# Banded attention phase (`prompt_band`): GpSimd scales prompt-tile softmax rows before the transposes; reciprocals and waits rearranged

A Trainium2 kernel in raw Bass, reviewed for correctness before it was run.

## The reference

~~~python
import jax, jax.numpy as jnp
from jax import lax
import numpy as np
D_MODEL = 1024
BATCH = 1
SEQ = 2048
DEPTH = 2
DEC_BATCH = 8
DEC_SEQ = 16
PAST_LEN = 128
CHUNK = 64
N_PAST_CHUNKS = 8
PAST_BAND = N_PAST_CHUNKS * CHUNK
BAND = (N_PAST_CHUNKS + 1) * CHUNK
MIX_WIDTH = 3 * D_MODEL // 4
X_WIDTH = D_MODEL // 4
D_INNER = MIX_WIDTH + X_WIDTH
HD_A = 64
H_A = MIX_WIDTH // HD_A
REL_CLIP = 128
DK_B = 128
DV_B = 128
H_B = MIX_WIDTH // DK_B
H_X = 4
HD_X = X_WIDTH // H_X
N_MEM = 256
N_MIXERS = 2
N_A = (DEPTH + 1) // 2
N_B = DEPTH // 2
D_PROJ = 3 * MIX_WIDTH + X_WIDTH + D_INNER
EPS = 1e-6
NEG = -1e30
F32 = jnp.float32
kernel_name = 'hybrid_streaming_encoder_step'
def rmsnorm(x, g):
    x32 = x.astype(F32)
    y = x32 * lax.rsqrt(jnp.mean(x32 * x32, axis=-1, keepdims=True) + EPS)
    return (y * g.astype(F32)).astype(x.dtype)
def heads(t, h, d):
    return t.reshape(*t.shape[:-1], h, d)
def rel_bias_lookup(table, dist):
    idx = jnp.clip(dist, -REL_CLIP, REL_CLIP) + REL_CLIP
    return table[:, idx].astype(F32)
def band_attn_prompt(q, k, v, table):
    b, t = q.shape[:2]
    nc = t // CHUNK
    qc = q.reshape(b, nc, CHUNK, H_A, HD_A)
    pad = ((0, 0), (N_PAST_CHUNKS, 0), (0, 0), (0, 0), (0, 0))
    kp = jnp.pad(k.reshape(b, nc, CHUNK, H_A, HD_A), pad)
    vp = jnp.pad(v.reshape(b, nc, CHUNK, H_A, HD_A), pad)
    kb = jnp.concatenate([kp[:, j:j + nc] for j in range(N_PAST_CHUNKS + 1)], axis=2)
    vb = jnp.concatenate([vp[:, j:j + nc] for j in range(N_PAST_CHUNKS + 1)], axis=2)
    s = jnp.einsum('bcqhd,bckhd->bchqk', qc, kb).astype(F32) * (HD_A ** -0.5)
    dist = PAST_BAND + jnp.arange(CHUNK)[:, None] - jnp.arange(BAND)[None, :]
    s = s + rel_bias_lookup(table, dist)
    valid = (jnp.arange(BAND) // CHUNK)[None, :] >= (N_PAST_CHUNKS - jnp.arange(nc))[:, None]
    s = jnp.where(valid[None, :, None, None, :], s, NEG)
    p = jax.nn.softmax(s, axis=-1).astype(v.dtype)
    o = jnp.einsum('bchqk,bckhd->bcqhd', p, vb)
    return o.reshape(b, t, MIX_WIDTH)
def band_attn_sample(q, k, v, k_cache, v_cache, table):
    b, s_len = q.shape[:2]
    L = k_cache.shape[1]
    kk = jnp.concatenate([k_cache.astype(k.dtype), k], axis=1)
    vv = jnp.concatenate([v_cache.astype(v.dtype), v], axis=1)
    s = jnp.einsum('bqhd,bkhd->bhqk', q, kk).astype(F32) * (HD_A ** -0.5)
    dist = L + jnp.arange(s_len)[:, None] - jnp.arange(L + s_len)[None, :]
    s = s + rel_bias_lookup(table, dist)
    p = jax.nn.softmax(s, axis=-1).astype(v.dtype)
    o = jnp.einsum('bhqk,bkhd->bqhd', p, vv)
    return o.reshape(b, s_len, MIX_WIDTH)
def hgrn2_inputs(a, b, c, lb):
    q = heads(a, H_B, DK_B).astype(F32)
    z = heads(b, H_B, DK_B).astype(F32)
    i = heads(c, H_B, DV_B).astype(F32)
    lbh = lb.reshape(H_B, DK_B)
    log_f = jnp.logaddexp(jnp.log(lbh), jnp.log1p(-lbh) + jax.nn.log_sigmoid(z))
    k = (1.0 - lbh) * jax.nn.sigmoid(-z)
    return q, k, i, log_f
def hgrn2_block(S, q, k, i, log_f):
    t = q.shape[1]
    A = jnp.cumsum(log_f, axis=1)
    causal = jnp.tril(jnp.ones((t, t), dtype=bool))
    diff = A[:, :, None] - A[:, None, :]
    decay = jnp.exp(jnp.where(causal[None, :, :, None, None], diff, -jnp.inf))
    attn = jnp.einsum('bthk,btshk,bshk->bhts', q, decay, k)
    o = jnp.einsum('bhts,bshv->bthv', attn, i) + jnp.einsum('bthk,bhkv->bthv', q * jnp.exp(A), S)
    a_last = A[:, -1]
    S_new = jnp.exp(a_last)[..., None] * S + jnp.einsum('bshk,bshv->bhkv', k * jnp.exp(a_last[:, None] - A), i)
    return S_new, o
def hgrn2_prompt(q, k, i, log_f):
    b, t = q.shape[:2]
    nb = t // CHUNK
    def to_blocks(u):
        return u.reshape(b, nb, CHUNK, *u.shape[2:]).swapaxes(0, 1)
    S0 = jnp.zeros((b, H_B, DK_B, DV_B), F32)
    S, o = lax.scan(lambda S, xs: hgrn2_block(S, *xs), S0,
                    (to_blocks(q), to_blocks(k), to_blocks(i), to_blocks(log_f)))
    return S, o.swapaxes(0, 1).reshape(b, t, H_B, DV_B)
def hgrn2_out(o, g, dtype):
    o = rmsnorm(o, g.reshape(H_B, DV_B))
    return o.reshape(*o.shape[:-2], MIX_WIDTH).astype(dtype)
def mem_kv(mem, g, w):
    kv = rmsnorm(mem, g) @ w
    return heads(kv[..., :X_WIDTH], H_X, HD_X), heads(kv[..., X_WIDTH:], H_X, HD_X)
def cross_attn(q, mk, mv):
    s = jnp.einsum('bthd,bmhd->bhtm', q, mk.astype(q.dtype)).astype(F32) * (HD_X ** -0.5)
    p = jax.nn.softmax(s, axis=-1).astype(q.dtype)
    o = jnp.einsum('bhtm,bmhd->bthd', p, mv.astype(q.dtype))
    return o.reshape(*o.shape[:-2], X_WIDTH)
def in_proj(x, g, w):
    p = rmsnorm(x, g) @ w
    m = MIX_WIDTH
    return (p[..., :m], p[..., m:2 * m], p[..., 2 * m:3 * m],
            heads(p[..., 3 * m:3 * m + X_WIDTH], H_X, HD_X), p[..., 3 * m + X_WIDTH:])
def out_proj(x, mix_o, xq, mk, mv, gate, w):
    y = jnp.concatenate([mix_o, cross_attn(xq, mk, mv)], axis=-1) * jax.nn.silu(gate)
    return x + y @ w
def setup_inputs(seed: int = 0) -> dict:
    key = jax.random.key(seed)
    ks = jax.random.split(key, 18)
    band_len = min(PAST_BAND, PAST_LEN)
    def nrm(k, shape, s=1.0):
        return s * jax.random.normal(k, shape, F32)
    return {
        'x_prompt': nrm(ks[0], (BATCH, SEQ, D_MODEL)),
        'x_sample': nrm(ks[1], (DEC_BATCH, DEC_SEQ, D_MODEL)),
        'cache_a_k': nrm(ks[2], (N_A, DEC_BATCH, band_len, H_A, HD_A)),
        'cache_a_v': nrm(ks[3], (N_A, DEC_BATCH, band_len, H_A, HD_A)),
        'state_b': nrm(ks[4], (N_B, DEC_BATCH, H_B, DK_B, DV_B), 0.3),
        'cache_mem_k': nrm(ks[5], (DEPTH, DEC_BATCH, N_MEM, H_X, HD_X)),
        'cache_mem_v': nrm(ks[6], (DEPTH, DEC_BATCH, N_MEM, H_X, HD_X)),
        'mem_prompt': nrm(ks[7], (BATCH, N_MEM, D_MODEL)),
        'ln_g': 1.0 + nrm(ks[8], (DEPTH, D_MODEL), 0.02),
        'w_in': nrm(ks[9], (DEPTH, D_MODEL, D_PROJ), D_MODEL ** -0.5),
        'w_out': nrm(ks[10], (DEPTH, D_INNER, D_MODEL), D_INNER ** -0.5),
        'rel_bias_table': nrm(ks[11], (N_A, H_A, 2 * REL_CLIP + 1), 0.5),
        'lower_bounds': nrm(ks[12], (N_B, MIX_WIDTH)),
        'hgrn_norm_g': 1.0 + nrm(ks[13], (N_B, MIX_WIDTH), 0.02),
        'mem_norm_g': 1.0 + nrm(ks[14], (DEPTH, D_MODEL), 0.02),
        'w_mem_kv': nrm(ks[15], (DEPTH, D_MODEL, 2 * X_WIDTH), D_MODEL ** -0.5),
        'final_g': 1.0 + nrm(ks[16], (D_MODEL,), 0.02),
    }
def reference(x_prompt, x_sample, cache_a_k, cache_a_v, state_b, cache_mem_k, cache_mem_v, mem_prompt,
              ln_g, w_in, w_out, rel_bias_table, lower_bounds, hgrn_norm_g, mem_norm_g, w_mem_kv, final_g):
    lb_all = jnp.cumsum(jax.nn.softmax(lower_bounds.astype(F32), axis=0), axis=0)
    lb_all = lb_all - lb_all[:1]
    xp, xs = x_prompt, x_sample
    ak_p, av_p, sb_p, mk_pl, mv_pl, ak_s, av_s, sb_s = [], [], [], [], [], [], [], []
    for l in range(DEPTH):
        j = l // N_MIXERS
        mk_p, mv_p = mem_kv(mem_prompt, mem_norm_g[l], w_mem_kv[l])
        a_p, b_p, c_p, xq_p, g_p = in_proj(xp, ln_g[l], w_in[l])
        a_s, b_s, c_s, xq_s, g_s = in_proj(xs, ln_g[l], w_in[l])
        if l % N_MIXERS == 0:
            k_p, v_p = heads(b_p, H_A, HD_A), heads(c_p, H_A, HD_A)
            o_p = band_attn_prompt(heads(a_p, H_A, HD_A), k_p, v_p, rel_bias_table[j])
            k_s, v_s = heads(b_s, H_A, HD_A), heads(c_s, H_A, HD_A)
            o_s = band_attn_sample(heads(a_s, H_A, HD_A), k_s, v_s, cache_a_k[j], cache_a_v[j], rel_bias_table[j])
            keep = min(PAST_BAND, k_p.shape[1])
            ak_p.append(k_p[:, -keep:])
            av_p.append(v_p[:, -keep:])
            ak_s.append(k_s)
            av_s.append(v_s)
        else:
            S_p, o = hgrn2_prompt(*hgrn2_inputs(a_p, b_p, c_p, lb_all[j]))
            o_p = hgrn2_out(o, hgrn_norm_g[j], xp.dtype)
            S_s, o = hgrn2_block(state_b[j].astype(F32), *hgrn2_inputs(a_s, b_s, c_s, lb_all[j]))
            o_s = hgrn2_out(o, hgrn_norm_g[j], xs.dtype)
            sb_p.append(S_p.astype(xp.dtype))
            sb_s.append(S_s.astype(state_b.dtype))
        xp = out_proj(xp, o_p, xq_p, mk_p, mv_p, g_p, w_out[l])
        xs = out_proj(xs, o_s, xq_s, cache_mem_k[l], cache_mem_v[l], g_s, w_out[l])
        mk_pl.append(mk_p)
        mv_pl.append(mv_p)
    y_prompt = rmsnorm(xp, final_g)
    y_sample = rmsnorm(xs, final_g)
    return (y_prompt, y_sample, jnp.stack(ak_p), jnp.stack(av_p), jnp.stack(sb_p), jnp.stack(mk_pl), jnp.stack(mv_pl),
            jnp.stack(ak_s), jnp.stack(av_s), jnp.stack(sb_s))
_drawn_inputs = setup_inputs
def setup_inputs(seed=0):
    import zlib
    import numpy as np
    out = dict(_drawn_inputs(seed))
    spreads = {}
    factors = {'hgrn_norm_g': 6.024, 'mem_norm_g': 2.773, 'final_g': 2.858}
    for name, (base, spread) in spreads.items():
        noise = np.random.default_rng([zlib.crc32(name.encode()), seed]).standard_normal(out[name].shape)
        drawn = base * np.exp(spread * noise) if base else spread * noise
        out[name] = __import__('jax').numpy.asarray(drawn.astype(out[name].dtype))
    for name, factor in factors.items():
        out[name] = (out[name] * factor).astype(out[name].dtype)
    return out
~~~

## The kernel before

This version passed the check below.

Parts that the change does not touch are left out, as marked.

~~~python
from contextlib import ExitStack
import concourse.bass as bass
from concourse import mybir
F32 = mybir.dt.float32
F32R = mybir.dt.float32r
U32 = mybir.dt.uint32
ALU = mybir.AluOpType
ACT = mybir.ActivationFunctionType
AX_X = mybir.AxisListType.X
P = 128
D = 1024
KD = D // P
SEQ = 2048
NT = SEQ // P
TS = NT
NTOK = SEQ + P
SB, SL = 8, 16
MIX = 768
MG = MIX // P
HA, HD = 12, 64
HX = 4
NMEM = 256
XW = HX * HD
NG = (3 * MIX + XW + D) // P
CHUNK = 64
BAND = 640
CLIP = 128
EPS = 1e-6
DEPTH = 2
BIG = 1e30
GQ, GK, GV, GX, GG = 0, MG, 2 * MG, 3 * MG, 3 * MG + 2
HALF, SHALF = 2 * P, P // 2
PASSES, TERMS, WPAIRS = NT // 4, 7, NG // 2
STEPS = TERMS * WPAIRS
ORDER = [0, 1, 2] + list(range(GG // 2, NG // 2)) + list(range(3, GG // 2))
# ... lines 36 to 50 left out
BLOCKS = [(0, 512), (512, 512), (1024, 384), (1408, 384), (1792, 384)]
NBLK = len(BLOCKS)
# ... lines 53 to 70 left out
class Semaphores:
# ... lines 72 to 75 left out
    def __call__(self, name):
        self.held.append(self.ctx.enter_context(self.nc.semaphore(name)))
        return self.held[-1]
    def software(self, name):
        return self._software.enter_context(self.nc.semaphore(name))
# ... lines 81 to 112 left out
class Early:
    COUNT, TILES = 5, [TS, 0, 1, 2, 3]
# ... lines 115 to 144 left out
class Opening:
    RING = 5
    SWIDE = 2 * P + P
# ... lines 148 to 196 left out
class Sample:
    STEPS = 4
# ... lines 199 to 245 left out
class Halves:
    SLOTS = TERMS + 2
    SUMS = {0: ((0, 0), (1, 1), ALU.add), 2: ((1, 0), (0, 0), ALU.subtract), 4: ((0, 1), (1, 1), ALU.subtract),
            5: ((0, 0), (0, 1), ALU.add), 6: ((1, 0), (1, 1), ALU.add)}
    PLAIN = {1: (0, 0), 3: (1, 1)}
# ... lines 251 to 278 left out
    MADE = {0: {0: 1, 2: 2, 4: 3, 5: 4, 6: 5}, 1: {0: 1, 6: 2, 2: 3, 5: 4, 4: 5}}
# ... lines 280 to 295 left out
class Terms:
    SUMS = {0: ((0, 0), (1, 1), ALU.add), 1: ((1, 0), (1, 1), ALU.add), 3: ((0, 0), (0, 1), ALU.add),
            5: ((1, 0), (0, 0), ALU.subtract), 6: ((0, 1), (1, 1), ALU.subtract)}
    PLAIN = {2: (1, 1), 4: (0, 0)}
    ON_DVE, ON_POOL = (0, 1, 3), (5, 6)
# ... lines 301 to 385 left out
class Room:
    WIDE = 2 * (HALF + SHALF)
# ... lines 388 to 402 left out
def hybrid_encoder(nc, x_prompt, x_sample, cache_a_k, cache_a_v, state_b, cache_mem_k, cache_mem_v, mem_prompt,
# ... lines 404 to 407 left out
    with top, nc.allow_non_contiguous_dma(reason="channel vectors onto partitions, and the small bias table"):
        def dram(name, shape):
            return nc.dram_tensor(name, shape, F32, kind="Internal").ap()
        def sb_in(ctx):
            return lambda name, shape, dt=F32: ctx.enter_context(nc.sbuf_tensor(name, shape, dt))
        def sb_far_in(ctx):
            return lambda name, shape, dt=F32: ctx.enter_context(nc.sbuf_tensor(name, shape, dt, side="right"))
        def ps_in(ctx):
            return lambda name, shape, dt=F32: ctx.enter_context(nc.psum_tensor(name, shape, dt))
# ... lines 417 to 510 left out
def begin(nc, sem, sb_in, ps_in, v, x, w, x_of, keep):
# ... lines 512 to 514 left out
    RING, PIECES, PER = 5, 8, 2
    order = ["m0", "m1", TS, 0, 1, 2, 3]
    S_ALL = len(order)
    s_in = [sem(f"bg_in{i}") for i in range(S_ALL)]
    HELD = [0, 1, 2, 3, 0, 1, 0, 1]
# ... lines 520 to 531 left out
    LAST = S_ALL - 1
# ... lines 533 to 538 left out
    with ExitStack() as ctx:
# ... lines 540 to 548 left out
        TP = [[ps(f"bg_tp{i}{h}", [P, 512]) for h in range(2)] for i in range(2)]
        KV = [ps(f"bg_kv{i}", [P, 512]) for i in range(4)]
# ... lines 551 to 778 left out
def project(nc, l, sem, ps_in, v, x, w, x_of, proj, keep, room, early, samp, opening):
    ident, g_ln, neg_half = v["ident"], v["g_ln"], v["neg_half"]
    ALL, TILES = PASSES * STEPS, 4 * (PASSES - 1)
# ... lines 782 to 788 left out
    TURNS = [(0, 0), (1, 0), (2, 0), (0, 1), (3, 1), (4, 1), (3, 0), (4, 0), (1, 1), (2, 1)]
    ON_ACT = [(2, 0), (4, 1), (4, 0), (2, 1)]
    LOWS = {5: 1, 6: 3, 8: 0, 10: 2, 12: 4, 13: 5, 14: 6}
    if l:
        x.evacuated = 8
    RAWS, TURNED = x.evacuated, len(TURNS) * l
# ... lines 795 to 802 left out
    COUNT = {plain: 0, gate: 1, forget: 2}
# ... lines 804 to 815 left out
    NOUT, LATER = (3, 13) if l else (2, 11)
    def stored(q):
        return 16 * sum(1 + 2 * (i < WPAIRS) for i in range(q % NOUT, q + 1, NOUT))
    with ExitStack() as ctx:
# ... lines 820 to 834 left out
        TP = ps(f"pj{l}_tp", [P, 512])
        SPACE = [B76[:, 0], B76[:, 1], B1[:], B52[:, 1], B4[:], B52[:, 0], TP[:], B3[:]]
        BANK = [B1[:], B52[:, 1], B4[:], B52[:, 0], B3[:], B76[:, 1], B76[:, 0]]
# ... lines 838 to 1247 left out
class Next:
    MASKED, BLK = 6, P // 4
    ROWS, LATE_ROWS = (0, 1, 2, 3, 6, 7, 4, 5), (6, 7)
# ... lines 1251 to 1269 left out
    def load_gate(self, sp, proj, t):
        sp.dma_start(self.gate[:, 0:3], self.cols(proj, GG, 3, t)).then_inc(self.s_ldg, 16)
        sp.dma_start(self.gate[:, 4:7], self.cols(proj, GG + 3, 3, t)).then_inc(self.s_ldg, 16)
        sp.dma_start(self.gate[:, 3:KD:4], self.cols(proj, GG + MG, 2, t)).then_inc(self.s_ldg, 16)
def sample_mix(nc, sem, sb_in, sb_far_in, ps_in, v, o_s, woh, wol, wor, samp, ahead):
    ident, proj, seqmask, neg_half = v["ident"], v["proj"], v["seqmask"], v["neg_half"]
    l, LEVELS, QUADS, QR, H3 = 1, 5, 4, 32, MG // 2
    ROWS, PLAIN_ROWS = Next.ROWS, (4, 5)
# ... lines 1278 to 1287 left out
    with ExitStack() as ctx:
# ... lines 1289 to 1311 left out
        XA = ps("sm_X", [P, 4 * 512])
        X = [XA[:, 512 * i:512 * (i + 1)] for i in range(4)]
        TP = [ps(f"sm_TP{i}", [P, 512]) for i in range(2)]
        OB = ps("sm_OB", [P, 1024])
# ... lines 1316 to 1325 left out
        with nc.Block() as block:
# ... lines 1327 to 1348 left out
            def _(pool):
# ... lines 1350 to 1379 left out
                pool.wait_ge(s_ms, 1)
                nc.gpsimd.tensor_tensor(rs[:], ms[:], neg_half[:, 0:MG], ALU.pow).then_inc(s_rs, 1)
            def masked(i):
                return 3 + 3 * i
            @block.tensor
            def _(pe):
# ... lines 1386 to 1429 left out
                def turn(u):
                    pe.wait_ge(s_exp, u + 1)
                    if u >= 2:
                        pe.wait_ge(s_xp, u - 1)
# ... lines 1434 to 1459 left out
                def sums(h):
                    hs = slice(h * P, (h + 1) * P)
                    pe.wait_ge(s_kz, h + 1)
                    if h == 0:
                        pe.wait_ge(s_exp, HX)
                    wait(pe, s_new, h)
                    for b in range(SB):
# ... lines 1467 to 1513 left out
            def _(dve):
# ... lines 1515 to 1570 left out
                for h in range(MG):
                    if h + 2 < MG:
                        spread_queries(h + 2)
                    if h == MG - 1:
                        dve.wait_ge(s_sq, MG)
                        nc.vector.tensor_scalar(ms[:], ssq[:], 1.0 / P, EPS, ALU.mult, ALU.add).then_inc(s_ms, 1)
                        dve.wait_ge(s_exp, HX)
                        nc.vector.reciprocal(rx[:], tot[:]).then_inc(s_rx, 1)
                        dve.wait_ge(s_pv, HX)
                        dve.wait_ge(s_rx, 1)
# ... lines 1581 to 1586 left out
                    if h < 4:
                        weights_low(h)
                dve.wait_ge(s_rs, 1)
                for at, n in ((0, 4), (4, 2)):
                    cs = slice(at * P, (at + n) * P)
# ... lines 1592 to 1594 left out
            def _(act):
# ... lines 1596 to 1602 left out
                def exp(u):
                    act.wait_ge(s_mn, u + 1)
                    nc.scalar.activation(se[u][:], se[u][:], ACT.Exp, bias=mn[:, u:u + 1], scale=-1.0,
                                         accum_out=tot[:, u:u + 1]).then_inc(s_exp, 1)
                def probs(u):
                    act.wait_ge(s_xt, u + 1)
                    nc.scalar.copy(pt[u][:], TP[u % 2][:]).then_inc(s_xp, 1)
                def decay(h):
                    act.wait_ge(s_o, h + 1)
# ... lines 1612 to 1649 left out
def prompt_band(nc, l, sem, sb_in, sb_far_in, ps_in, v, early, opening):
    ident, proj, mem_kT, mem_v, seqmask = (v[n] for n in ("ident", "proj", "mem_kT", "mem_v", "seqmask"))
    PAIRS, RING, LOW = KD, Opening.RING, 3
    TILES = NT + 1
    U_ALL = TILES * PAIRS
    XP, QUADS, QR = HX // 2, 4, 32
    SWIDE = Opening.SWIDE
    FIRST = (6, 0, 7, 1, 2, 3, 4, 5)
    s_sc, s_min, s_exp, s_rs, s_tp, s_eva, s_evd, s_pv, s_gr = (
        sem(f"pb_{n}") for n in ("sc", "min", "exp", "rs", "tp", "eva", "evd", "pv", "gr"))
    s_tv, s_va, s_vd, s_y, s_yh, s_yl, s_op, s_xadd, s_bias, s_rb = (
        sem(f"pb_{n}") for n in ("tv", "va", "vd", "y", "yh", "yl", "op", "xadd", "bias", "rb"))
    s_kt, s_kea, s_ked, s_tk, s_tka, s_tkd, s_off, s_wl, s_wh = (
        sem(f"pb_{n}") for n in ("kt", "kea", "ked", "tk", "tka", "tkd", "off", "wl", "wh"))
    s_ldk, s_ldx = ([sem(f"pb_{n}{i}") for i in range(2)] for n in ("ldk", "ldx"))
    s_ldq, s_ldv, s_ldg = ([first, sem(f"pb_{n}1")] for n, first in (("ldq", opening.s_ldq), ("ldv", opening.s_ldv), ("ldg", opening.s_ldg)))
    s_raw = opening.s_raw + [sem(f"pb_raw{i}") for i in range(3, PAIRS)]
    s_val = opening.s_val + [sem(f"pb_val{i}") for i in range(3, PAIRS)]
    s_w = [sem(f"pb_w{k}") for k in range(KD)]
    s_pb1, s_pb2, s_vo = (sem(f"pb_{n}") for n in ("pb1", "pb2", "vo"))
    s_sb = opening.s_sb
    s_ko, s_last = early.s_ko, early.s_last
    s_stx = [sem.software(f"pb_stx{i}") for i in range(2)]
    with ExitStack() as ctx:
# ... lines 1674 to 1707 left out
        SC, TP = [six[:, 0], six[:, 1]], six[:, 2]
        OB = ps("pb_OB", [P, 512])
        OP = ps("pb_OP", [P, 512])
# ... lines 1711 to 1714 left out
        KEYS = [own, late, [opening.k2], [own[0]], [late[0]], [vspare[:, 0]], [own[0]], [late[0]]]
        VALS = [[vspare[:, 0], vspare[:, 1]], [vspare[:, 2], kspare], [opening.v2], [own[1]], [late[1]], [vspare[:, 1]],
                [vspare[:, 2]], [own[1]]]
        TURN = [OP[:], SC[0][:, 512:1024], SC[1][:, 512:1024]]
# ... lines 1719 to 1731 left out
        def group_of(T, p):
            return p if T else (p - XP) % KD
        def tiles_of(T, p):
            if T == 0:
                return 4 if p < XP else 3
# ... lines 1737 to 1745 left out
        def rounds_before(p):
            return sum(rounds(i) for i in range(p))
        def gate_loads(job):
            return 16 * (job // 2 + 1) + (16 if job % 2 == 0 else 0)
        def sum_of(job, half):
# ... lines 1751 to 1755 left out
        FROM = [[0, 1536], [896, 2432]]
# ... lines 1757 to 1766 left out
        with nc.Block() as block:
            @block.sync
            def _(sp):
# ... lines 1770 to 1778 left out
                def load_values(T):
                    wait(sp, s_tv, T)
                    sp.dma_start(tT[:], cols(GV, MG, T)).then_inc(s_ldv[T % 2], 16)
                def load_gate(job):
                    wait(sp, s_y, 2 * job - 2)
                    sp.dma_start(gt[job % 2][:], cols(GG, KD, job)).then_inc(s_ldg[job % 2], 16)
                def load_x(job):
                    wait(sp, s_stx[job % 2], 16 * (job // 2))
# ... lines 1787 to 1808 left out
                def store_values(T):
                    sp.wait_ge(s_va, T + 1)
                    sp.wait_ge(s_vd, T + 1)
                    if T == 0:
                        out = v["a_v_sample"][0].rearrange("b s h d -> (b s) (h d)")
# ... lines 1814 to 1877 left out
                for i in range(4):
                    sp.wait_ge(s_tka, i + 2)
                    sp.wait_ge(s_tkd, i + 2)
                    sp.dma_start(v["a_k_prompt"][0, 0, i * P:(i + 1) * P].rearrange("p h d -> p (h d)"),
                                 (pt[i][1][:] if i < 2 else q[i - 2][:].rearrange("p g n -> p (g n)"))).then_inc(s_ko, 16)
                sp.wait_ge(s_xadd, 2 * NT + 2)
                sp.dma_start(v["x_mid"][tile_of(NT)], xt[NT % 2][:]).then_inc(s_last, 16)
                sp.wait_ge(s_vo, 16 * 5)
            @block.gpsimd
            def _(pool):
                def store(job):
                    pool.wait_ge(s_xadd, 2 * job + 2)
                    pool.dma_start(v["x_mid"][tile_of(job)], xt[job % 2][:]).then_inc(s_stx[job % 2], 16)
                def spread(u):
                    at = 2 * (u % 2)
                    pool.wait_ge(s_rs, u + 1)
                    wait(pool, s_tp, 2 * u - 2)
                    nc.gpsimd.tensor_copy(rb[u % 2][:].rearrange("p (h n) -> p h n", n=HD),
                                          rs[:, at:at + 2].unsqueeze(2).to_broadcast([P, 2, HD])).then_inc(s_rb, 1)
                for u in range(U_ALL):
                    T, p = step(u)
                    n = tiles_of(T, p)
                    spread(u)
                    if p == 0:
                        pool.wait_ge(s_ldg[T % 2], gate_loads(T))
                    pool.wait_ge(s_evd, 2 * u + 2)
                    nc.gpsimd.tensor_tensor(gt[T % 2][:, p], gt[T % 2][:, p], pt[u % 2][1][:, n * P:(n + 1) * P], ALU.mult
                                            ).then_inc(s_gr, 1)
                    if T == 0 and p == 5:
                        pool.wait_ge(s_pb1, 16)
                        pool.wait_ge(s_gr, u + 1)
                        nc.gpsimd.memset(bias[0:64, :, BAND - CHUNK:], BIG).then_inc(s_bias, 1)
                        pool.wait_ge(s_bias, 1)
                    if T == 1 and p == MG:
                        pool.wait_ge(s_pb2, 16)
                        pool.wait_ge(s_gr, u + 1)
                        nc.gpsimd.memset(bias[64:P, :, 0:CHUNK], BIG).then_inc(s_bias, 1)
                        pool.wait_ge(s_bias, 2)
                    if T and p == PAIRS - 1:
                        store(T - 1)
                for t in range(early.COUNT):
                    early.root(nc, pool, t)
            @block.tensor
            def _(pe):
                def keys_turn(p, r):
                    n = rounds_before(p) + r
                    if r == 0:
                        pe.wait_ge(s_raw[p], 16 * len(KEYS[p]))
# ... lines 1926 to 1932 left out
                def scores_sample(u, p):
                    done = rounds_before(p + 1)
                    pe.wait_ge(s_kea, (done + 1) // 2)
                    pe.wait_ge(s_ked, done // 2)
                    wait(pe, s_min, 2 * u)
                    for qd in range(QUADS):
# ... lines 1939 to 1956 left out
                def scores(u):
# ... lines 1958 to 1967 left out
                    elif u > PAIRS + 1:
                        pe.wait_ge(s_eva, 2 * u - 1 - u % 2)
                        pe.wait_ge(s_evd, 2 * u - 1 - u % 2)
                        if p == 0:
                            pe.wait_ge(s_va, T + 1)
                            pe.wait_ge(s_vd, T + 1)
                    if is_cross(T, p):
                        for h in range(2):
# ... lines 1976 to 1981 left out
                    while at < n:
# ... lines 1983 to 1987 left out
                        for h in range(2):
# ... lines 1989 to 1992 left out
                            if done:
                                ins.then_inc(s_sc, done)
                        at += size
                def turn(u, h):
                    T, p = step(u)
                    n = tiles_of(T, p)
                    low = low_of(n)
                    done = 2 * u + h
                    to = turned_to(u, h)
                    pe.wait_ge(s_exp, done + 1)
                    if T == 0:
                        wait(pe, s_eva, done)
                        wait(pe, s_evd, done)
                    elif u % 2 == 0:
                        pe.wait_ge(s_exp if is_cross(T, p) else s_min, 2 * u + 3)
                    elif h == 0 and u % 2:
                        pe.wait_ge(s_eva, 2 * u - 1)
                        pe.wait_ge(s_evd, 2 * u - 1)
                    if u == 0 and h == 0:
                        pe.wait_ge(s_tka, 1)
                        pe.wait_ge(s_tkd, 1)
                    if T == 0 and p == MG + 1 and h == 0:
                        pe.wait_ge(s_va, 2)
                        pe.wait_ge(s_vd, 2)
                    for i in range(n):
                        at = i * P if i < low else 512 + (i - low) * P
                        ins = nc.tensor.transpose(to[:, at:at + P], se[u % 2][h][:, i * P:(i + 1) * P], ident[:])
                    if h:
                        pe.wait_ge(s_rb, u + 1)
                        at = 512 + (n - low) * P
                        ins = nc.tensor.transpose(to[:, at:at + P], rb[u % 2][:], ident[:])
                    ins.then_inc(s_tp, 1)
                def values_sample(p):
                    pt_of = pt[p % 2]
                    slot = p % 4 * P
                    pe.wait_ge(s_val[p], 16 * (len(VALS[p]) + (1 if p == 1 else 0)))
                    if p >= XP:
# ... lines 2030 to 2051 left out
                def values(u):
# ... lines 2053 to 2056 left out
                    if p % 4 == 0:
                        wait(pe, s_y, 2 * T + p // 4)
                    if T == 0:
                        values_sample(p).then_inc(s_pv, 1)
# ... lines 2061 to 2078 left out
                def turn_values(T):
                    pe.wait_ge(s_ldv[T % 2], 16 * (T // 2 + 1))
                    wait(pe, s_eva, 2 * (PAIRS * (T - 1) + MG + 1))
                    wait(pe, s_evd, 2 * (PAIRS * (T - 1) + MG + 1))
                    turn_six(TP if T < 2 else SC[1], lambda g: tT[:, g]).then_inc(s_tv, 1)
                def turn_keys(n, T):
                    slot = T % RING
                    if n == 0:
                        pe.wait_ge(s_ldk[0], 16)
                        pe.wait_ge(s_va, 1)
                        pe.wait_ge(s_vd, 1)
                    else:
                        pe.wait_ge(s_eva, 2 * U_ALL)
                        pe.wait_ge(s_evd, 2 * U_ALL)
                        pe.wait_ge(s_tka, n)
                        pe.wait_ge(s_tkd, n)
                    turn_six(TP, lambda g: kring[:, g, slot * P:(slot + 1) * P]).then_inc(s_tk, 1)
                def project(job, first, last):
                    for n in range(first, last):
                        c, part = divmod(n, 3)
                        half, k = divmod(c, KD)
                        if part == 0 and k == 0 and (job, half) != (NT, 1):
                            wait(pe, s_xadd, 2 * job + half)
                        if part == 0 and k % 4 == 0:
                            pe.wait_ge(s_yh, 2 * job + k // 4 + 1)
                        if part == 2 and k % 4 == 0:
                            pe.wait_ge(s_yl, 2 * job + k // 4 + 1)
                        if job == 0 and part == 0 and half == 0:
                            pe.wait_ge(s_wl, FIRST.index(group_of(0, k)) + 1)
# ... lines 2108 to 2111 left out
                        if k == KD - 1 and part == 2:
                            ins.then_inc(s_op, 1)
                for r in range(4):
                    keys_turn(0, r)
# ... lines 2116 to 2128 left out
                    turn(p, 1)
                    if p + 2 < PAIRS:
                        keys_turn(p + 2, 1)
                    if p == MG:
                        turn_values(1)
                    values(p)
                scores(PAIRS + 1)
                for u in range(PAIRS, U_ALL, 2):
                    T, p = step(u)
                    lead = 3 if p == 0 and T > 1 else 0
                    project(T - 1, 6 * p, 6 * p + lead)
                    turn(u, 0)
                    project(T - 1, 6 * p + lead, 6 * p + 3 + lead)
                    turn(u, 1)
                    project(T - 1, 6 * p + 3 + lead, 6 * p + 6 + lead)
                    turn(u + 1, 0)
                    project(T - 1, 6 * p + 6 + lead, 6 * p + 9)
                    if p == MG and T < NT:
                        turn_values(T + 1)
# ... lines 2148 to 2159 left out
            def _(dve):
                def low_min(u, h):
                    T, p = step(u)
                    at = 2 * (u % 2) + h
# ... lines 2164 to 2174 left out
                    else:
                        if p == 0 and h == 0 and T <= 2:
                            dve.wait_ge(s_bias, T)
                        add = bias[:, 2 * p + h, (RING - n) * P:]
                    nc.vector.tensor_tensor_reduce(se[u % 2][h][:, 0:n * P], scores_at(u, h, 0, n), add, 1.0, 3e38, ALU.add, ALU.min,
                                                   mn[:, at:at + 1]).then_inc(s_min, 1)
                def inverse(u):
                    at = 2 * (u % 2)
                    dve.wait_ge(s_exp, 2 * u + 2)
                    nc.vector.reciprocal(rs[:, at:at + 2], tot[:, at:at + 2]).then_inc(s_rs, 1)
                def high(u, h):
                    T, p = step(u)
                    n = tiles_of(T, p)
                    low = low_of(n)
                    dve.wait_ge(s_tp, 2 * u + h + 1)
                    if h:
                        wait(dve, s_gr, u - 1)
                    width = (n - low + h) * P
                    if width:
                        ins = nc.vector.tensor_copy(pt[u % 2][h][:, low * P:low * P + width], turned_to(u, h)[:, 512:512 + width])
                    else:
                        ins = nc.vector.memset(pt[u % 2][h][:, BAND:BAND + 1], 0.0)
                    ins.then_inc(s_evd, 1)
                def keys_high(p, r):
                    n = rounds_before(p) + r
                    dve.wait_ge(s_kt, n + 1)
                    if p < XP:
# ... lines 2202 to 2207 left out
                def values_high(T):
                    dve.wait_ge(s_tv, T + 1)
                    if T == RING:
                        dve.wait_ge(s_vo, 16)
                    nc.vector.tensor_copy(vring[:, T % RING, 384:MIX], (TP if T < 2 else SC[1])[:, 512:896]).then_inc(s_vd, 1)
                def keys_out_high(n, dst):
                    dve.wait_ge(s_tk, n + 1)
# ... lines 2215 to 2220 left out
                def gate(job, b):
                    wait(dve, s_op, 2 * job - 2)
                    if job == 0 and b == 0:
                        for i in range(2):
                            dve.wait_ge(opening.s_st[i], opening.stores[i])
                    nc.vector.tensor_tensor(y_of(y, job, b), OB[:], gt[job % 2][:, 4 * b:4 * b + 4].rearrange("p k n -> p (k n)"),
                                            ALU.mult).then_inc(s_y, 1)
                def low_part(job, b):
                    dve.wait_ge(s_yh, 2 * job + b + 1)
                    nc.vector.tensor_tensor(y_of(yl, job, b), y_of(y, job, b),
                                            yh[job % 2][:, 4 * b:4 * b + 4].bitcast(F32).rearrange("p k n -> p (k n)"),
                                            ALU.subtract).then_inc(s_yl, 1)
                def add(job, half):
                    dve.wait_ge(s_op, 2 * job + half + 1)
                    dve.wait_ge(s_ldx[job % 2], 16 * (job // 2 + 1))
                    cs = slice(half * 512, half * 512 + 512)
                    nc.vector.tensor_tensor(xt[job % 2][:, cs], xt[job % 2][:, cs], sum_of(job, half), ALU.add).then_inc(s_xadd, 1)
                link = Chain(dve, s_off)
                link(nc.vector.tensor_reduce(par[:], seqmask[:].rearrange("p (b two) -> p two b", two=2), AX_X, ALU.add))
# ... lines 2240 to 2249 left out
                for p in range(PAIRS):
# ... lines 2251 to 2260 left out
                        weights_low(chunk_of(p - 1))
                    if p % 4 == 3:
                        dve.wait_ge(s_pv, p + 1)
                        dve.wait_ge(s_gr, p + 1)
                        gate(0, p // 4)
                    if p == MG:
                        values_high(1)
                low_min(PAIRS + 1, 0)
                low_min(PAIRS + 1, 1)
                inverse(PAIRS)
                for u in range(PAIRS, U_ALL, 2):
                    T, p = step(u)
                    high(u, 0)
                    inverse(u + 1)
                    high(u, 1)
                    if u == PAIRS:
                        weights_low(5)
                    high(u + 1, 0)
                    if p == MG and T < NT:
                        values_high(T + 1)
                    if u == PAIRS:
                        weights_low(6)
                    high(u + 1, 1)
                    if p % 4 == 0:
                        low_part(T - 1 if p == 0 else T, 1 - p // 4)
                    else:
                        add(T - 1, p // 4)
                    if u + 2 < U_ALL:
                        for v in (u + 2, u + 3):
                            low_min(v, 0)
                            low_min(v, 1)
                        inverse(u + 2)
                    if u == PAIRS:
                        weights_low(7)
                    if p % 4 == 2:
                        dve.wait_ge(s_pv, u + 2)
                        dve.wait_ge(s_gr, u + 2)
                        gate(T, p // 4)
                low_part(NT, 1)
                for i in range(4):
                    keys_out_high(i + 1, pt[i][1][:] if i < 2 else q[i - 2][:].rearrange("p g n -> p (g n)"))
                    early.mean(nc, dve, i)
                    if i:
                        early.scale(nc, dve, i - 1)
                    if i == 2:
                        add(NT, 0)
                early.scale(nc, dve, 3)
                early.mean(nc, dve, 4)
                early.scale(nc, dve, 4)
                add(NT, 1)
            @block.scalar
            def _(act):
                def exp(u, h):
                    T, p = step(u)
                    at = 2 * (u % 2) + h
                    act.wait_ge(s_min, 2 * u + h + 1)
                    if u >= 2:
                        act.wait_ge(s_rs, u - 1)
                    n = tiles_of(T, p) * P
                    src = scores_at(u, h, u % 2, NMEM // P) if is_cross(T, p) else se[u % 2][h][:, 0:n]
                    nc.scalar.activation(se[u % 2][h][:, 0:n], src, ACT.Exp, bias=mn[:, at:at + 1], scale=-1.0,
                                         accum_out=tot[:, at:at + 1]).then_inc(s_exp, 1)
                def low(u, h):
                    T, p = step(u)
                    at = low_of(tiles_of(T, p)) * P
                    act.wait_ge(s_tp, 2 * u + h + 1)
                    nc.scalar.copy(pt[u % 2][h][:, 0:at], turned_to(u, h)[:, 0:at]).then_inc(s_eva, 1)
                def keys_low(p, r):
                    n = rounds_before(p) + r
# ... lines 2330 to 2334 left out
                        ins = nc.scalar.copy(kring[:, 2 * r:2 * r + 2, turned_half(p)], TURN[n % 3].rearrange("p (a n) -> p a n", a=2))
                    ins.then_inc(s_kea, 1)
                def values_low(T):
                    act.wait_ge(s_tv, T + 1)
                    if T == RING:
                        act.wait_ge(s_vo, 16)
                    nc.scalar.copy(vring[:, T % RING, 0:384], (TP if T < 2 else SC[1])[:, 0:384]).then_inc(s_va, 1)
                def keys_out_low(n, dst):
                    act.wait_ge(s_tk, n + 1)
                    if n:
                        act.wait_ge(s_gr, U_ALL)
                    nc.scalar.copy(dst[:, 0:384], TP[:, 0:384]).then_inc(s_tka, 1)
                def weights_high(i):
                    k = FIRST[i]
                    act.wait_ge(s_w[k], 16)
                    nc.scalar.copy(woh[:, k], wraw[:, k]).then_inc(s_wh, 1)
                def y_high(job, b):
                    act.wait_ge(s_y, 2 * job + b + 1)
                    if job >= 2:
                        act.wait_ge(s_op, 2 * job - 2)
                    if job == 0 and b == 0:
                        for i in range(2):
                            act.wait_ge(opening.s_st[i], opening.stores[i])
                    nc.scalar.copy(yh[job % 2][:, 4 * b:4 * b + 4].rearrange("p k n -> p (k n)"), y_of(y, job, b)
                                   ).then_inc(s_yh, 1)
                nc.scalar.activation(warm[:], ident[:, 0:1], ACT.Exp)
                keys_low(0, 0)
# ... lines 2362 to 2407 left out
def prompt_hgrn(nc, l, sem, sb_in, ps_in, v, o_s, woh, wol, wor, ahead):
    ident, proj, mem_kT, mem_v, neg_half = (v[n] for n in ("ident", "proj", "mem_kT", "mem_v", "neg_half"))
    LEVELS, MASKED, STEPS, CHUNKS, LATE, BLK = 8, Next.MASKED, 7, 2 * KD, 11, Next.BLK
    JOBS = NT + 1
# ... lines 2412 to 2425 left out
    with ExitStack() as ctx:
# ... lines 2427 to 2450 left out
        SC = [ps(f"hg_SC{i}", [P, 512]) for i in range(3)]
        TP = ps("hg_TP", [P, 1024])
        OB = [ps(f"hg_OB{i}", [P, 512]) for i in range(2)]
        OP = ps("hg_OP", [P, 512])
        GROUPS = (0, 1, 2, 6, 3, 4, 5, 7)
        def heads_of(c):
            return [(h, slice(h * P, (h + 1) * P), slice((h - H3 * c) * P, (h - H3 * c + 1) * P)) for h in range(H3 * c, H3 * c + H3)]
        def three(a):
            return a.rearrange("p (h n) -> p h n", n=P)
        def two(a, width):
            return a[:].rearrange("p (n two m) -> p n two m", two=2, m=width)
        def tile_of(job):
# ... lines 2463 to 2478 left out
        with nc.Block() as block:
            @block.sync
            def _(sp):
                def load_values(t):
                    wait(sp, s_tv, t)
                    ahead.load_values(sp, proj, t)
                def load_queries(t):
# ... lines 2486 to 2492 left out
                def load_gate(job):
                    sp.wait_ge(s_y, 2 * job)
                    ahead.load_gate(sp, proj, tile_of(job))
                def load_x(job):
# ... lines 2497 to 2516 left out
            def _(pool):
# ... lines 2518 to 2521 left out
                def power(t, c):
                    pool.wait_ge(s_ms, 2 * t + c + 1)
                    wait(pool, s_o, 2 * t + c - 1)
                    cs = slice(H3 * c, H3 * c + H3)
                    nc.gpsimd.tensor_tensor(rs6[:, cs], ms[:, cs], neg_half[:, cs], ALU.pow).then_inc(s_rs, 1)
                def spread(t):
                    pool.wait_ge(s_inv, t + 1)
                    wait(pool, s_kn, 2 * t)
                    nc.gpsimd.tensor_copy(rb[:], rs[:].unsqueeze(2).to_broadcast([P, HX, HD])).then_inc(s_rb, 1)
                def final_power(job):
                    at = job % 2
# ... lines 2533 to 2541 left out
                def gate_sums(t):
                    pool.wait_ge(s_ldg, 48 * (t + 2))
                    for c in range(2):
                        pool.wait_ge(s_knd if c else s_kna, t + 1)
                        nc.gpsimd.tensor_tensor(gt[:, 4 * c + 3], gt[:, 4 * c + 3], knat[:, c, 384:512], ALU.mult).then_inc(s_gm, 1)
                for t in range(NT):
                    if t:
# ... lines 2549 to 2564 left out
            N_INIT = 3
            @block.tensor
            def _(pe):
                def claim(t, what):
                    n = place_of[t, what]
                    if n >= 3:
                        t0, before = owner[n - 3]
                        if isinstance(before, tuple):
# ... lines 2573 to 2575 left out
                            else:
                                pe.wait_ge(s_exp, HX * t0 + 2 * (c + 1))
                        elif before < MASKED:
                            pe.wait_ge(s_cp, MASKED * t0 + before + 1)
# ... lines 2580 to 2609 left out
                def turn_values(t):
# ... lines 2611 to 2614 left out
                    else:
                        pe.wait_ge(s_y, 2)
                    for h in range(MG):
                        at = (h % 3) * P + 512 * (h // 3)
                        ins = nc.tensor.transpose(TP[:, at:at + P], tT[:, h], ident[:])
                    ins.then_inc(s_tv, 1)
                def turn_outputs(job, c):
                    if job:
# ... lines 2623 to 2633 left out
                def project(job, first, last):
                    for c in range(first, last):
                        half, s = divmod(c, KD)
                        to = sum_of(job, half)
                        if s == 0:
                            wait(pe, s_xadd, 2 * job if job == JOBS - 1 else 2 * job + half)
                        if s % 4 == 0:
                            pe.wait_ge(s_yh, 2 * job + s // 4 + 1)
                        cs = slice(half * 512, half * 512 + 512)
                        g = GROUPS[s]
                        nc.tensor.matmul(to[:], yh[:, s], woh[:, g, cs], start=(s == 0), stop=False)
                        nc.tensor.matmul(to[:], yh[:, s], wol[:, g, cs], start=False, stop=False)
                        if s % 4 == 0:
                            pe.wait_ge(s_yl, 2 * job + s // 4 + 1)
                        ins = nc.tensor.matmul(to[:], yl[:, s], woh[:, g, cs], start=False, stop=(s == KD - 1))
                        if s == KD - 1:
                            ins.then_inc(s_op, 1)
                def cross_scores(t):
                    pe.wait_ge(s_ldq, 16 * (t + 1))
# ... lines 2653 to 2659 left out
                def cross_turn(t):
                    pe.wait_ge(s_y, 2 * t + 2)
                    for c in range(2):
                        pe.wait_ge(s_exp, HX * t + HX)
                        for i in range(4):
                            at = 512 * c + i * P
# ... lines 2666 to 2677 left out
                def turn_keys(t):
                    pe.wait_ge(s_st, STEPS * t + STEPS)
                    pe.wait_ge(s_ca, STEPS * t + STEPS)
                    pe.wait_ge(s_rb, t + 1)
                    pe.wait_ge(s_xa, t + 1)
                    pe.wait_ge(s_xd, t + 1)
# ... lines 2684 to 2758 left out
            def _(dve):
# ... lines 2760 to 2763 left out
                def norm(t, c):
                    dve.wait_ge(s_rs, 2 * t + c + 1)
                    wait(dve, s_ot, 2 * t + c + 1)
                    nc.vector.tensor_tensor(three(o[:, 384 * c:384 * c + 384]), three(OB[c][:, 0:384]),
# ... lines 2768 to 2775 left out
                def gate(job, c):
                    dve.wait_ge(s_ot, 2 * job + c + 1)
                    dve.wait_ge(s_ldg, 48 * (job + 1))
                    g = gt[:, 4 * c:4 * c + 4].rearrange("p k n -> p (k n)")
                    if job == 0:
# ... lines 2781 to 3022 left out
_INS = ['x_prompt', 'x_sample', 'cache_a_k', 'cache_a_v', 'state_b', 'cache_mem_k', 'cache_mem_v', 'mem_prompt',
        'ln_g', 'w_in', 'w_out', 'rel_bias_table', 'lower_bounds', 'hgrn_norm_g', 'mem_norm_g', 'w_mem_kv', 'final_g']
_OUTS = [(1, 2048, 1024), (8, 16, 1024), (1, 1, 512, 12, 64), (1, 1, 512, 12, 64), (1, 1, 6, 128, 128),
         (2, 1, 256, 4, 64), (2, 1, 256, 4, 64), (1, 8, 16, 12, 64), (1, 8, 16, 12, 64), (1, 8, 6, 128, 128)]
def kernel(**inputs):
# ... lines 3028 to 3033 left out
    for name in _INS:
        a = _np.ascontiguousarray(inputs[name])
        arrays[f"in_{name}_dram"] = a
        args.append(nc.dram_tensor(f"in_{name}_dram", a.shape, _mybir.dt.from_np(a.dtype), kind="ExternalInput").ap())
    for i, shape in enumerate(_OUTS):
        args.append(nc.dram_tensor(f"out_{i}_dram", shape, F32, kind="ExternalOutput").ap())
# ... lines 3040 to 3043 left out
~~~

## The change

For the prompt tiles (T ≥ 1), the change normalises each row of probabilities in place on GpSimd before TensorE transposes it. The transposed broadcast of the reciprocals and the per-pair multiply into the gate are then no longer needed there. Reciprocals are taken per half (`inverse_of`), so each half can move on as soon as its own exponentials are summed, and a new semaphore `s_nm` hands the scaled rows to TensorE. The sample tile (T = 0) keeps the old path. Three projection steps now also come before the first transpose at p = 2, 4 and 6, to cover the added latency.

~~~diff
--- before.py
+++ after.py
@@ -1656,10 +1656,10 @@
     SWIDE = Opening.SWIDE
     FIRST = (6, 0, 7, 1, 2, 3, 4, 5)
     s_sc, s_min, s_exp, s_rs, s_tp, s_eva, s_evd, s_pv, s_gr = (
         sem(f"pb_{n}") for n in ("sc", "min", "exp", "rs", "tp", "eva", "evd", "pv", "gr"))
-    s_tv, s_va, s_vd, s_y, s_yh, s_yl, s_op, s_xadd, s_bias, s_rb = (
-        sem(f"pb_{n}") for n in ("tv", "va", "vd", "y", "yh", "yl", "op", "xadd", "bias", "rb"))
+    s_tv, s_va, s_vd, s_y, s_yh, s_yl, s_op, s_xadd, s_bias, s_rb, s_nm = (
+        sem(f"pb_{n}") for n in ("tv", "va", "vd", "y", "yh", "yl", "op", "xadd", "bias", "rb", "nm"))
     s_kt, s_kea, s_ked, s_tk, s_tka, s_tkd, s_off, s_wl, s_wh = (
         sem(f"pb_{n}") for n in ("kt", "kea", "ked", "tk", "tka", "tkd", "off", "wl", "wh"))
     s_ldk, s_ldx = ([sem(f"pb_{n}{i}") for i in range(2)] for n in ("ldk", "ldx"))
     s_ldq, s_ldv, s_ldg = ([first, sem(f"pb_{n}1")] for n, first in (("ldq", opening.s_ldq), ("ldv", opening.s_ldv), ("ldg", opening.s_ldg)))
@@ -1893,28 +1893,37 @@
                     pool.wait_ge(s_rs, u + 1)
                     wait(pool, s_tp, 2 * u - 2)
                     nc.gpsimd.tensor_copy(rb[u % 2][:].rearrange("p (h n) -> p h n", n=HD),
                                           rs[:, at:at + 2].unsqueeze(2).to_broadcast([P, 2, HD])).then_inc(s_rb, 1)
-                for u in range(U_ALL):
+                def normalise(u, h):
                     T, p = step(u)
-                    n = tiles_of(T, p)
+                    at, n = 2 * (u % 2) + h, tiles_of(T, p) * P
+                    pool.wait_ge(s_rs, 2 * u - PAIRS + h + 1)
+                    nc.gpsimd.tensor_scalar(se[u % 2][h][:, 0:n], se[u % 2][h][:, 0:n], rs[:, at:at + 1], None, ALU.mult
+                                            ).then_inc(s_nm, 1)
+                for u in range(PAIRS):
+                    n = tiles_of(0, u)
                     spread(u)
-                    if p == 0:
-                        pool.wait_ge(s_ldg[T % 2], gate_loads(T))
+                    if u == 0:
+                        pool.wait_ge(s_ldg[0], gate_loads(0))
                     pool.wait_ge(s_evd, 2 * u + 2)
-                    nc.gpsimd.tensor_tensor(gt[T % 2][:, p], gt[T % 2][:, p], pt[u % 2][1][:, n * P:(n + 1) * P], ALU.mult
+                    nc.gpsimd.tensor_tensor(gt[0][:, u], gt[0][:, u], pt[u % 2][1][:, n * P:(n + 1) * P], ALU.mult
                                             ).then_inc(s_gr, 1)
-                    if T == 0 and p == 5:
+                    if u == 5:
                         pool.wait_ge(s_pb1, 16)
                         pool.wait_ge(s_gr, u + 1)
                         nc.gpsimd.memset(bias[0:64, :, BAND - CHUNK:], BIG).then_inc(s_bias, 1)
                         pool.wait_ge(s_bias, 1)
+                for u in range(PAIRS, U_ALL):
+                    T, p = step(u)
+                    for h in range(2):
+                        normalise(u, h)
                     if T == 1 and p == MG:
                         pool.wait_ge(s_pb2, 16)
-                        pool.wait_ge(s_gr, u + 1)
+                        pool.wait_ge(s_nm, 2 * (u - PAIRS) + 2)
                         nc.gpsimd.memset(bias[64:P, :, 0:CHUNK], BIG).then_inc(s_bias, 1)
                         pool.wait_ge(s_bias, 2)
-                    if T and p == PAIRS - 1:
+                    if p == PAIRS - 1:
                         store(T - 1)
                 for t in range(early.COUNT):
                     early.root(nc, pool, t)
             @block.tensor
@@ -1998,9 +2007,12 @@
                     n = tiles_of(T, p)
                     low = low_of(n)
                     done = 2 * u + h
                     to = turned_to(u, h)
-                    pe.wait_ge(s_exp, done + 1)
+                    if T:
+                        pe.wait_ge(s_nm, done - 2 * PAIRS + 1)
+                    else:
+                        pe.wait_ge(s_exp, done + 1)
                     if T == 0:
                         wait(pe, s_eva, done)
                         wait(pe, s_evd, done)
                     elif u % 2 == 0:
@@ -2016,9 +2028,9 @@
                         pe.wait_ge(s_vd, 2)
                     for i in range(n):
                         at = i * P if i < low else 512 + (i - low) * P
                         ins = nc.tensor.transpose(to[:, at:at + P], se[u % 2][h][:, i * P:(i + 1) * P], ident[:])
-                    if h:
+                    if h and T == 0:
                         pe.wait_ge(s_rb, u + 1)
                         at = 512 + (n - low) * P
                         ins = nc.tensor.transpose(to[:, at:at + P], rb[u % 2][:], ident[:])
                     ins.then_inc(s_tp, 1)
@@ -2134,9 +2146,9 @@
                     values(p)
                 scores(PAIRS + 1)
                 for u in range(PAIRS, U_ALL, 2):
                     T, p = step(u)
-                    lead = 3 if p == 0 and T > 1 else 0
+                    lead = 3 if p or T > 1 else 0
                     project(T - 1, 6 * p, 6 * p + lead)
                     turn(u, 0)
                     project(T - 1, 6 * p + lead, 6 * p + 3 + lead)
                     turn(u, 1)
@@ -2181,16 +2193,20 @@
                 def inverse(u):
                     at = 2 * (u % 2)
                     dve.wait_ge(s_exp, 2 * u + 2)
                     nc.vector.reciprocal(rs[:, at:at + 2], tot[:, at:at + 2]).then_inc(s_rs, 1)
+                def inverse_of(u, h):
+                    at = 2 * (u % 2) + h
+                    dve.wait_ge(s_exp, 2 * u + h + 1)
+                    nc.vector.reciprocal(rs[:, at:at + 1], tot[:, at:at + 1]).then_inc(s_rs, 1)
                 def high(u, h):
                     T, p = step(u)
                     n = tiles_of(T, p)
                     low = low_of(n)
                     dve.wait_ge(s_tp, 2 * u + h + 1)
-                    if h:
+                    if h and u < PAIRS + 2:
                         wait(dve, s_gr, u - 1)
-                    width = (n - low + h) * P
+                    width = (n - low + (h if T == 0 else 0)) * P
                     if width:
                         ins = nc.vector.tensor_copy(pt[u % 2][h][:, low * P:low * P + width], turned_to(u, h)[:, 512:512 + width])
                     else:
                         ins = nc.vector.memset(pt[u % 2][h][:, BAND:BAND + 1], 0.0)
@@ -2266,13 +2282,15 @@
                     if p == MG:
                         values_high(1)
                 low_min(PAIRS + 1, 0)
                 low_min(PAIRS + 1, 1)
-                inverse(PAIRS)
+                inverse_of(PAIRS, 0)
+                inverse_of(PAIRS, 1)
                 for u in range(PAIRS, U_ALL, 2):
                     T, p = step(u)
+                    inverse_of(u + 1, 0)
                     high(u, 0)
-                    inverse(u + 1)
+                    inverse_of(u + 1, 1)
                     high(u, 1)
                     if u == PAIRS:
                         weights_low(5)
                     high(u + 1, 0)
@@ -2285,17 +2303,19 @@
                         low_part(T - 1 if p == 0 else T, 1 - p // 4)
                     else:
                         add(T - 1, p // 4)
                     if u + 2 < U_ALL:
-                        for v in (u + 2, u + 3):
-                            low_min(v, 0)
-                            low_min(v, 1)
-                        inverse(u + 2)
+                        low_min(u + 2, 0)
+                        low_min(u + 2, 1)
+                        low_min(u + 3, 0)
+                        inverse_of(u + 2, 0)
+                        low_min(u + 3, 1)
+                        inverse_of(u + 2, 1)
                     if u == PAIRS:
                         weights_low(7)
                     if p % 4 == 2:
                         dve.wait_ge(s_pv, u + 2)
-                        dve.wait_ge(s_gr, u + 2)
+                        dve.wait_ge(s_ldg[T % 2], gate_loads(T))
                         gate(T, p // 4)
                 low_part(NT, 1)
                 for i in range(4):
                     keys_out_high(i + 1, pt[i][1][:] if i < 2 else q[i - 2][:].rearrange("p g n -> p (g n)"))
@@ -2313,9 +2333,9 @@
                 def exp(u, h):
                     T, p = step(u)
                     at = 2 * (u % 2) + h
                     act.wait_ge(s_min, 2 * u + h + 1)
-                    if u >= 2:
+                    if 2 <= u < PAIRS + 2:
                         act.wait_ge(s_rs, u - 1)
                     n = tiles_of(T, p) * P
                     src = scores_at(u, h, u % 2, NMEM // P) if is_cross(T, p) else se[u % 2][h][:, 0:n]
                     nc.scalar.activation(se[u % 2][h][:, 0:n], src, ACT.Exp, bias=mn[:, at:at + 1], scale=-1.0,
@@ -2340,10 +2360,8 @@
                         act.wait_ge(s_vo, 16)
                     nc.scalar.copy(vring[:, T % RING, 0:384], (TP if T < 2 else SC[1])[:, 0:384]).then_inc(s_va, 1)
                 def keys_out_low(n, dst):
                     act.wait_ge(s_tk, n + 1)
-                    if n:
-                        act.wait_ge(s_gr, U_ALL)
                     nc.scalar.copy(dst[:, 0:384], TP[:, 0:384]).then_inc(s_tka, 1)
                 def weights_high(i):
                     k = FIRST[i]
                     act.wait_ge(s_w[k], 16)
~~~

## The check

The check is the build for the chip, then a run in the instruction-level simulator with its race detector on. The run must end, and the outputs must be finite and agree with the reference within bounds. The ways it can end:

A. it passes
B. a data race: two accesses to the same memory (SBUF, PSUM or DRAM) that nothing orders, a PSUM bank conflict among them
C. a semaphore race: a wait that different increments can meet, or an increment or clear that is not ordered with a wait and can change what the wait sees
D. deadlock or hang: instructions wait on each other for ever, whether the build finds the cycle, the simulator stops, or the run times out
E. NaN or inf turns up in an output or on the way
F. wrong values: finite, but they differ from the reference by more than the check allows
G. a read of memory that was never written or still holds another tile's data, or an access out of bounds
H. the build refuses the kernel: no space, an operand or instruction that the hardware rules do not allow, or a check of the builder such as low-precision accumulation
I. the chip stops the program with an error

## The review, before the run

`PAIRS` = 8, `U_ALL` = 136, and units 0..7 are the sample tile.

**Counts.**
- `s_rs`: `inverse` gives 8 for units 0..7. Then `inverse_of` runs in the order (8,0), (8,1), (9,0), (9,1), (10,0) and so on, so (u,h) brings it to 8 + 2(u−8) + h + 1. That equals `2 * u - PAIRS + h + 1`, which Pool waits for. The last value is 264.
- `s_nm`: `normalise(u, h)` brings it to 2(u−8)+h+1, equal to TensorE's `done - 2 * PAIRS + 1`. The bias memset's `2 * (u - PAIRS) + 2` matches too.
- `s_gr` now stops at 8. The remaining visible waits are the sample gate's p+1 (at most 8) and `high`'s u−1 for u < 10 (at most 8). The `U_ALL` wait in `keys_out_low` and the prompt gate's wait are gone.
- `s_ldg`: `gate_loads` gives 32, 16, 48, …, 160. The load for job T+2 waits for `s_y` of 2T+2, so only one load per slot is in flight.

**`se`.** ACT writes it, then `s_exp`, DVE, `s_rs`, Pool, `s_nm` and TensorE follow in a chain. `low_min(u+2, h)` overwrites it after `high(u, h)`, which waited for `s_tp`. A cross unit's `exp` follows that `low_min` through `s_min`.

**`rs`.** `inverse_of(u+2, h)` comes after `high(u, h)`, hence after the transpose and the Pool read. `inverse_of(9, 0)` now precedes `high(8, 0)`, but `gate(0, 1)` has already waited for `s_gr` of 8, so `spread(7)` is finished.

**`tot`.** This deserves the least trust. `exp` no longer waits for `s_rs` from u = 10 on, so `s_min` has to protect the old sum without it. On DVE, `inverse_of(u-2, h)` precedes `low_min(u, h)`: (u+1,0) and (u+1,1) open the iteration and `low_min(u+3, ·)` closes it. With DVE's strict FIFO, the later increment covers the earlier read. For u = 8 and 9 the kept wait asks for 7 and 8, which are `inverse(6)` and `inverse(7)`.

**`pt`.** Pool no longer reads it for T ≥ 1. A half with no high tiles now takes the memset at column `BAND`, still after `s_tp` and still counted in `s_evd`. The sample's reciprocal columns end at 640, so column 640 is free.

**PSUM.** `turn(u, 0)` still waits for `s_min` or `s_exp` of 2u+3. `turn(u, 1)` now also follows `low_min(u+1, 1)` through `inverse_of(u, 1)`, which is stricter than before. TensorE's dropped direct `s_exp` wait is implied by the chain.

**Deadlock, `lead`.**
- At p = 2, n = 12 means k = 4. It needs `s_yh` and `s_yl` of 2·job+2, and `low_part(job, 1)` sits in DVE's p = 0 iteration. For job 0 it needs `s_wl` of 5, and even the last of the eight weight chunks comes in DVE's u = 8 iteration.
- At p = 4, half 1 needs `s_xadd` of 2·job+1. `add(job, 0)` is in DVE's p = 2 iteration, and its `s_op` comes from TensorE's p = 2 steps.
- With lead 3 the ranges are 6p..+3, +3..+6, +6..+9 and an empty one, so no step is lost or repeated.

**Deadlock, Pool and DVE.** `inverse_of(u+1, 0)` before `high(u, 0)` needs `exp(u+1, 0)`. If ACT puts `low(u, 0)` first, that needs `turn(u, 0)`, whose `s_nm` wait rests on reciprocals from the previous iteration; for a cross unit it also waits for `s_exp` of 2u+3, so there `exp(u+1, 0)` must not stand behind `low(u, 0)`. `store(T-1)` waits for `add(T-1, 1)` after both normalises of p = 7, so the add's producers are not held. The `s_pb2` wait now also precedes `normalise(15, 0)`. That load's issue point is not shown, but the old order needed it before `turn(15, 1)`.

**Numerics.** The row scaling commutes with the value product, and masked tiles still have positive sums. Pool touches only SBUF, and `rs` is a legal [P, 1] scalar.

Remaining doubt is the unseen ACT order and the semaphore budget for one more name.

A 82, B 5, C 2, D 5, E 1, F 2, G 0, H 3, I 0

Forecast: A

## The result

The version passed the check. It also gave the right result on a Trainium2 chip.

## An earlier try

An earlier version of this change failed with a data race:

~~~text
RaceCondition: Serialization hazard (Pool instruction with Q7 core 4 writing SBUF partitions 64-79 then Pool instruction with Q7 core 0 writing SBUF partitions 64-79): the earlier instruction is Pool instruction #114 and engine Pool is only synchronized with Pool instructions through #112 when the current instruction issues; two Q7 cores both reading, or both writing, the same 16 SBUF partitions at the same time can corrupt data and hang the Pool engine (seen on trn2 hardware). Make the Pool engine wait for the earlier instruction's completion before it issues the current one.
Earlier instruction:
I-11430 :  PL TensorScalarPtr wait:S[pb_rs]>=22 out=[dt.float32@pb_se01_set:[[640, 128], [1, 256]]] in=[dt.float32@pb_se01_set:[[640, 128], [1, 256]], dt.float32@pb_rs_set+1:[[4, 128], [1, 1]]] op0=AluOpType.mult reverse0=False op1=AluOpType.bypass reverse1=False apply_transpose=False is_tensor_scalar_addr=False is_scalar_tensor_tensor=False is_tensor_tensor_scan=False negate_second_output=False  update:S[pb_nm]++1
Current instruction:
[cut]
~~~

From that version to this one:

~~~diff
--- before.py
+++ after.py
@@ -1913,19 +1913,21 @@
                         pool.wait_ge(s_gr, u + 1)
                         nc.gpsimd.memset(bias[0:64, :, BAND - CHUNK:], BIG).then_inc(s_bias, 1)
                         pool.wait_ge(s_bias, 1)
                 for u in range(PAIRS, U_ALL):
                     T, p = step(u)
                     for h in range(2):
                         normalise(u, h)
                     if T == 1 and p == MG:
                         pool.wait_ge(s_pb2, 16)
+                        pool.wait_ge(s_nm, 2 * (u - PAIRS) + 2)
                         nc.gpsimd.memset(bias[64:P, :, 0:CHUNK], BIG).then_inc(s_bias, 1)
+                        pool.wait_ge(s_bias, 2)
                     if p == PAIRS - 1:
                         store(T - 1)
                 for t in range(early.COUNT):
                     early.root(nc, pool, t)
             @block.tensor
             def _(pe):
                 def keys_turn(p, r):
                     n = rounds_before(p) + r
                     if r == 0:
~~~

## Which parts matter

Each of these was run through the same check:

- the change without its part at lines 2297 to 2345 (from `dve.wait_ge(s_gr, u + 2)`) of the kernel before: deadlocked ("DeadlockException: Deadlock detected! / simulate(): machine quiescent with 24 timeline(s) still parked — deadlock: /   core 0 I-11167: parked on SemWait { wait: SyncWait { sync_type: semaphore, id: 186, ant_name: Some("pb_stx0"), wait_mode: sem_ge_imm, wait_value: Some(16), wait_reg: None }, receive_overhead_ns: 0 }")

## Why

The version passed the check and gave the right result on a Trainium2 chip. Two shown runs decide the riskiest places. The rest is reading.

**Pool memset against the row scaling.** The new loop runs `normalise(u, h)` twice per unit. At T = 1, p = `MG` it also runs `nc.gpsimd.memset(bias[64:P, :, 0:CHUNK], BIG)`. The two touch different tensors, so no data dependence joins them, but they use the same 16 partitions through different Q7 cores.

The earlier try failed here. The printed instruction waits for `pb_rs` of 22. From `2 * u - PAIRS + h + 1` = 22 follows 2u + h = 29, so u = 14 and h = 1. That is the last scaling before the memset, and the operands `pb_se01` and `pb_rs_set+1` fit.

The message has core 4 writing partitions 64-79 and then core 0 writing the same ones. That fits a memset that starts at partition 64, although the second instruction is cut. The Trainium skill's "GPSIMD Engine Reference" states that consecutive Pool instructions do not order the Q7 cores against each other.

The wait that orders the printed scaling before the memset is `pool.wait_ge(s_nm, 2 * (u - PAIRS) + 2)`. At u = 14 it waits for 14, which is the increment of `normalise(14, 1)`. `pool.wait_ge(s_bias, 2)` keeps the next scaling behind the memset. The two waits came in together; which of them alone would do was not run. Neighbouring scalings all span 128 partitions from partition 0, and the detector accepted them with no such completion wait between them.

**Waits on a semaphore that stopped counting.** `s_gr` is now incremented only in `for u in range(PAIRS)`, so it ends at 8. Every wait on it for more than 8 had to change. The left-out part covers three edits: the prompt gate's wait, the guard in `exp`, and `s_gr` of `U_ALL` in `keys_out_low`. Without them the run deadlocked.

In code order, DVE's u = 10 iteration (p = 2) runs `add(0, 0)` and then reaches `dve.wait_ge(s_gr, u + 2)`, which asks for 12 and has 8. `add(0, 1)` stands later, in the u = 14 iteration. So `s_xadd` stays at 1 and Pool's `store(0)`, which needs 2, is never issued. The value 16 on `pb_stx0` is what `load_x(2)` waits for, and that is the printed parked wait. The DVE wait itself is derived, not printed. ACT's wait for 136 could not have been met either. The old `exp` guard would only have been too weak, since `s_rs` now rises by two per unit; alone it was not run.

**The gate load.** Pool used to wait for `s_ldg`, so `s_gr` covered the load for DVE. With Pool out of the path, `dve.wait_ge(s_ldg[T % 2], gate_loads(T))` has to stand on DVE. Deleting the old wait without this one would leave `gate` unordered with its DMA (not run).

**`rs` and `tot`.** For u above 8 in DVE's loop, `inverse_of(u + 1, 0)` overwrites a column that `normalise(u - 1, 0)` read. `high(u - 1, 0)`, in DVE's previous iteration, already waited for that unit's transpose, which waits for `s_nm`. For `tot`, from u = 10 on, `low_min(u, h)` follows `inverse_of(u - 2, h)` on DVE, and `exp` waits for its `s_min`.

**Not settled.** The larger `lead`, the dropped `exp` guard and the ACT order were not run apart. Part of the ACT and TensorE code is left out, so their freedom from deadlock rests on the passing run.

## On a chip

This version did run right on a Trainium2 chip. A right result on a chip does not test the Q7 ordering by itself: the tool message says the unordered form "can corrupt data and hang the Pool engine", so the argument for that order rests on the message, the two waits in the code and the GPSIMD page. Nothing shown says how many chip runs were made.

## The review in hindsight

The forecast A was right. The step that a shown run bears out is the count: "`s_gr` now stops at 8", followed by a check of the waits on it. That list leaves out the memset's wait for 6 at u = 5, which is met. The run with the later waits put back deadlocked, as that count implies.

There is one real gap. The review wrote that the memset's `2 * (u - PAIRS) + 2` "matches too", which checks the number but not the purpose. It never said what this wait and `pool.wait_ge(s_bias, 2)` protect. `se` and `bias` are different tensors, so a review by buffer sees no need for them. Yet the earlier try lacked both and failed with a race at that spot. The start partition in `bias[64:P, ...]` beside scalings over all 128 partitions was the place to look. The GPSIMD page says that Pool instructions do not order the Q7 cores; that core 0 can write partitions 64-79 is shown by the tool message, not by that page. The kernel before also had a completion wait on each side of this memset.

The review gave least trust to `tot`, and its argument there is sound: `low_min` follows the reciprocal on DVE, and `exp` waits for `s_min`.

The remark that the sample gate had already drained `spread(7)` before `inverse_of(9, 0)` was also worked out from the code.

## What to carry to other kernels

When an engine is taken out of part of a loop, recount the semaphore it fed and check every remaining wait against the new final value. If the old wait also carried a DMA's completion, give the consumer that wait directly. On Pool, look at start partitions and not only at tensors: an instruction that starts at another partition can reach the same 16 partitions through a different Q7 core, so check for a completion wait both before it and between it and the next Pool instruction on those partitions.
